# A change to a kernel

A Trainium2 kernel in raw Bass. Each change is traced through the code before it is run; then its result is given, and at the end why.

## The inputs

From the reference program:

~~~python
D_MODEL = 1024
BATCH = 1
SEQ = 512
DEPTH = 1
N_HEADS = 8
HEAD_DIM = 64
ATTN_WIDTH = N_HEADS * HEAD_DIM
MOBA_BLOCK = 256
MOBA_TOPK = 3
Q_CHUNK = 128
POOL_WINDOWS = (2, 4, 8, 16)
N_POOL_GROUPS = len(POOL_WINDOWS)
POOL_WIDTH = D_MODEL // 2
POOL_GROUP_IN = POOL_WIDTH // N_POOL_GROUPS
POOL_GROUP_OUT = D_MODEL // N_POOL_GROUPS
N_BRANCHES = 2
IN_PROJ_WIDTH = 3 * ATTN_WIDTH + POOL_WIDTH + N_BRANCHES * D_MODEL
N_EXPERT_GROUPS = 4
EXPERTS_PER_GROUP = 8
N_EXPERTS = N_EXPERT_GROUPS * EXPERTS_PER_GROUP
TOP_K_INNER = 2
EXPERT_HIDDEN = 256
N_ADA = 6
EPS = 1e-6
kernel_name = "hybrid_moba_pool_hiermoe_adaln"
_drawn_inputs = setup_inputs
def setup_inputs(seed: int = 0) -> dict:
    key = jax.random.key(seed)
    ks = jax.random.split(key, 24)
    f32 = jnp.float32
    L, D = DEPTH, D_MODEL
    def nrm(k, shape, s):
        return jax.random.normal(k, shape, f32) * s
    return {
        "x": nrm(ks[0], (BATCH, SEQ, D), 1.0),
        "c": nrm(ks[1], (BATCH, D), 1.0),
        "w_ada": nrm(ks[2], (L, D, N_ADA * D), 0.5 * D ** -0.5),
        "b_ada": nrm(ks[3], (L, N_ADA * D), 0.01),
        "norm1": 1.0 + nrm(ks[4], (L, D), 0.05),
        "w_in": nrm(ks[5], (L, D, IN_PROJ_WIDTH), D ** -0.5),
        "q_norm": 1.0 + nrm(ks[6], (L, HEAD_DIM), 0.05),
        "k_norm": 1.0 + nrm(ks[7], (L, HEAD_DIM), 0.05),
        "w_attn_up": nrm(ks[8], (L, ATTN_WIDTH, D), ATTN_WIDTH ** -0.5),
        "w_pool": nrm(ks[9], (L, N_POOL_GROUPS, POOL_GROUP_IN, POOL_GROUP_OUT), POOL_GROUP_IN ** -0.5),
        "pool_scale": 1.0 + nrm(ks[10], (L, D), 0.1),
        "w_out": nrm(ks[11], (L, D, D), D ** -0.5),
        "norm2": 1.0 + nrm(ks[12], (L, D), 0.05),
        "w_router_g": nrm(ks[13], (L, D, N_EXPERT_GROUPS), D ** -0.5),
        "b_router_g": nrm(ks[14], (L, N_EXPERT_GROUPS), 0.01),
        "w_router_e": nrm(ks[15], (L, D, N_EXPERTS), D ** -0.5),
        "b_router_e": nrm(ks[16], (L, N_EXPERTS), 0.01),
        "w1": nrm(ks[17], (L, N_EXPERT_GROUPS, EXPERTS_PER_GROUP, D, EXPERT_HIDDEN), D ** -0.5),
        "w3": nrm(ks[18], (L, N_EXPERT_GROUPS, EXPERTS_PER_GROUP, D, EXPERT_HIDDEN), D ** -0.5),
        "w2": nrm(ks[19], (L, N_EXPERT_GROUPS, EXPERTS_PER_GROUP, EXPERT_HIDDEN, D), EXPERT_HIDDEN ** -0.5),
    }
def setup_inputs(seed=0):
    import zlib
    import numpy as np
    out = dict(_drawn_inputs(seed))
    spreads = {}
    factors = {'b_ada': 4.5,
     'norm1': 5.324,
     'q_norm': 8.0,
     'k_norm': 8.0,
     'pool_scale': 3.319,
     'norm2': 3.939,
     'b_router_g': 8.0,
     'b_router_e': 8.0}
    for name, (base, spread) in spreads.items():
        noise = np.random.default_rng([zlib.crc32(name.encode()), seed]).standard_normal(out[name].shape)
        drawn = base * np.exp(spread * noise) if base else spread * noise
        out[name] = __import__('jax').numpy.asarray(drawn.astype(out[name].dtype))
    for name, factor in factors.items():
        out[name] = (out[name] * factor).astype(out[name].dtype)
    return out
~~~

## The kernel

This version passes the check below. Parts that the changes do not touch are left out, as marked.

~~~python
from contextlib import ExitStack
import concourse.bass as bass
from concourse import mybir
F32 = mybir.dt.float32
F32R = mybir.dt.float32r
BF16 = mybir.dt.bfloat16
I32 = mybir.dt.int32
ALU = mybir.AluOpType
ACT = mybir.ActivationFunctionType
AX = mybir.AxisListType
P = 128
T, D = 512, 1024
TT, KT = T // P, D // P
# ... lines 14 to 27 left out
CH = 512
# ... lines 29 to 35 left out
def hybrid_trunk(nc, x, c, w_ada, b_ada, norm1, w_in, q_norm, k_norm, w_attn_up, w_pool, pool_scale, w_out,
# ... lines 37 to 52 left out
    with ctx:
# ... lines 54 to 57 left out
        bank = ctx.enter_context(nc.psum_tensor("bank", [P, 8, CH], F32))
        xs = sb("xs", [P, TT, D])
        hT_at = nc.sbuf_base
        hT = sb("hT", [P, KT, T])
# ... lines 62 to 80 left out
        cols = sb("cols", [P, 12, KT])
# ... lines 82 to 85 left out
        cth = cols[:, 10, :]
# ... lines 87 to 104 left out
        hH = nc.alloc_sbuf_tensor_at("hT_high", [P, KT, T], F32R, offset=arena_at + 4 * 4096)
        wHL = nc.alloc_sbuf_tensor_at("w_in_parts", [P, 2, 2, KT, P], F32R, offset=late_at + 4 * 4096)
        wH, wL = wHL[:, 0], wHL[:, 1]
        cH = nc.alloc_sbuf_tensor_at("w_in_chunk_high", [P, KT, CH], F32R, offset=late_at + 4 * 8192)
# ... lines 109 to 133 left out
        AR = arena[:, :]
        OU = late[:, 0:8192]
        MG = late[:, 8192:12288]
        mergedT = MG.rearrange("p (k t) -> p k t", k=KT)
        slot = [carve(AR, 0, 4096), OU[:, 0:4096], OU[:, 4096:8192], carve(AR, 4096, 4096),
# ... lines 139 to 150 left out
        rows = [acc[:, n % 2, CH * (n // 2):CH * (n // 2 + 1)] for n in range(4)]
        sqbuf = probs[:, 0, 0, :]
        xn = MG.rearrange("p (t d) -> p t d", t=TT)
        xn2 = hT[:, :, :].rearrange("p a b -> p (a b)").rearrange("p (t d) -> p t d", t=TT)
# ... lines 155 to 161 left out
        HT = hT[:, :, :].rearrange("p a b -> p (a b)")
# ... lines 163 to 177 left out
        mod_cols = cols[:, 10:12, :]
# ... lines 179 to 229 left out
        CHUNKS = [("ada", 1, 0), ("ada", 0, 0), ("in", 0), ("ada", 1, 1), ("ada", 0, 1), ("in", 1), ("ada", 2, 0),
# ... lines 231 to 235 left out
        ADA_NOW = [k for k in CHUNKS[:5] if k[0] == "ada"]
        ADA = [k for k in CHUNKS[5:] if k[0] == "ada"]
        IN = [k for k in CHUNKS if k[0] == "in"]
        UNITS = 4 * len(IN)
        U_K, U_V, U_P, U_GP, U_GA = 4, 8, 12, 16, 24
        def slot_of(k):
            return SLOT[at[k]]
        def turn_of(k):
            return SLOT[:at[k] + 1].count(slot_of(k))
        STEPS = HP * TT
        slot_loaded = [sem(f"slot_loaded{i}") for i in range(5)]
# ... lines 247 to 261 left out
        xT_ready = sem("xT_ready")
        hT_dve = sem("hT_dve")
        hT_act = sem("hT_act")
        ada_used = sem("ada_used")
        ada_rows_done = sem("ada_rows_done")
        ada_rows_out = sem("ada_rows_out")
        ada_cols_done = sem("ada_cols_done")
# ... lines 269 to 273 left out
        cH_used = sem("cH_used")
        cH_ready = sem("cH_ready")
        cL_ready = sem("cL_ready")
        hT_used = sem("hT_used")
        hH_ready = sem("hH_ready")
# ... lines 279 to 285 left out
        unit_done = sem("unit_done")
# ... lines 287 to 374 left out
        C_, N1, N2, PS, BA = 0, 1, 2, 3, 4
# ... lines 376 to 379 left out
        def overflow_blocks(eng, n, body, before=None, after=None):
# ... lines 381 to 396 left out
        SIDE = ([("g1", 0), ("g1", 1), ("cols", 1)] + [("B", m) for m in range(KT)]
                + [("cols", 0), ("g2", 0), ("g2", 1)] + [("A", m) for m in range(KT)])
# ... lines 399 to 401 left out
            if n == 1:
                return 6
            return 7 if n < FIRST_A or (n - FIRST_A) % 2 == 0 else 6
        def unit_bank(u):
            return u if u < U_K else u % 2
        def unit_weights(u):
            w = slot[slot_of(IN[u // 4])].rearrange("p (k n) -> p k n", k=KT)
            return w[:, :, P * (u % 4):P * (u % 4 + 1)]
        def drained(eng, u):
            if u < U_V:
                eng.wait_ge(unit_drained_dve, u + 1)
            else:
                eng.wait_ge(unit_drained_act, u - U_V + 1)
        @block.sync
        def _(sp):
            sp.dma_start(cols[:, C_, :], c.rearrange("b (p k) -> (b p) k", k=KT)).then_inc(c_loaded, 16)
            for n, k in enumerate(CHUNKS):
                if n == 1:
                    for t in range(TT):
                        sp.dma_start(xs[:, t, :], x_v[t]).then_inc(x_loaded[t], 16)
                if n >= 5:
                    before = [m for m in range(n) if SLOT[m] == SLOT[n]]
                    old = CHUNKS[before[-1]] if before else None
                    if old is None:
                        pass
                    elif old[0] == "in":
                        units = 4 * (IN.index(old) + 1)
                        if units <= U_K:
                            sp.wait_ge(unit_done, units)
                        elif units <= U_P:
# ... lines 432 to 439 stand in the diff
                    sp.wait_ge(side_done, len(SIDE))
                if k in ADA_NOW:
                    a = D * k[1] + CH * k[2]
                    src = ada_v[:, :, a:a + CH]
                    dst = slot[SLOT[n]].rearrange("p (k n) -> p k n", k=KT)
                elif k[0] == "ada":
                    src = ada_v[:, 4 * k[2]:4 * k[2] + 4, D * k[1]:D * (k[1] + 1)]
                    dst = slot[SLOT[n]].rearrange("p (k n) -> p k n", k=4)
                elif k[0] == "in":
                    src = win_v[:, :, CH * k[1]:CH * (k[1] + 1)]
                    dst = slot[SLOT[n]].rearrange("p (k n) -> p k n", k=KT)
                    if k == IN[0]:
                        sp.dma_start(dst[:, 0:KT // 2], src[:, 0:KT // 2]).then_inc(first_half_loaded, 16)
                        continue
                elif k[0] == "up":
                    src = wup_v
                    dst = slot[SLOT[n]].rearrange("p (k n) -> p k n", k=HP)
                else:
                    src = wout_v[:, :, CH * k[1]:CH * (k[1] + 1)]
                    dst = slot[SLOT[n]].rearrange("p (k n) -> p k n", k=KT)
                sp.dma_start(dst, src).then_inc(slot_loaded[SLOT[n]], 16)
                if k == ADA_NOW[-1]:
                    n0 = at[IN[0]]
                    sp.dma_start(slot[SLOT[n0]].rearrange("p (k n) -> p k n", k=KT)[:, KT // 2:KT],
                                 win_v[:, KT // 2:KT, 0:CH]).then_inc(slot_loaded[SLOT[n0]], 16)
            sp.wait_ge(side_drained, len(SIDE))
            def load13(e, s):
                sp.dma_start(w13[s][:, 0].rearrange("p k f -> p (k f)"), w1_v[e]).then_inc(w13_loaded[s], 16)
                sp.dma_start(w13[s][:, 1].rearrange("p k f -> p (k f)"), w3_v[e]).then_inc(w13_loaded[s], 16)
            def load13_half(e, s, half):
# ... lines 470 to 571 left out
        def _(pe):
            mm = nc.tensor.matmul
            def chunk_here(k):
                pe.wait_ge(slot_loaded[slot_of(k)], 16 * turn_of(k))
            def x_transposes(ks, t):
                for k in ks:
                    last = nc.tensor.transpose(bank[:, k, P * t:P * (t + 1)],
                                               xn[:, t, P * k:P * (k + 1)], ident[:, :])
                last.then_inc(xT_ready, 1)
            def unit_half(u, h):
                ch = IN[u // 4]
                w = slot[slot_of(ch)].rearrange("p (k n) -> p k n", k=KT)
                if u == 0 and h == 0:
                    pe.wait_ge(first_half_loaded, 16)
                elif u == 0:
                    chunk_here(ch)
                elif u >= U_K and h == 0:
                    if u >= U_P:
                        pe.wait_ge(wL_ready, u - U_P + 1)
                    drained(pe, u - 2)
                m = P * (u % 4)
                for k in range(4 * h, 4 * h + 4):
                    if u == 0:
                        pe.wait_ge(hT_act if k % 2 else hT_dve, k // 2 + 1)
                    if u == U_K:
                        pe.wait_ge(hL_ready, k + 1)
                    if u in (U_K, U_V):
                        pe.wait_ge(cL_ready, KT * (u // 4 - 1) + k + 1)
                    if u < U_K:
                        last = mm(bank[:, unit_bank(u), :], hT[:, k, m:m + P], w[:, k, :], start=k == 0, stop=k == 7)
                        if u == U_K - 1 and k < KT - 1:
                            last.then_inc(hT_used, 1)
                    elif u < U_P:
                        mm(bank[:, u % 2, :], hH[:, k, m:m + P], cH[:, k, :], start=k == 0, stop=False)
                        mm(bank[:, u % 2, :], hH[:, k, m:m + P], cL[:, k, :], start=False, stop=False)
                        last = mm(bank[:, u % 2, :], hL[:, k, m:m + P], cH[:, k, :], start=False, stop=k == 7)
                        if u == U_V - 1 and k < KT - 1:
                            last.then_inc(cH_used, 1)
                    else:
                        b = u % 2
                        mm(bank[:, b, :], wH[:, b, k, :], hH[:, k, :], start=k == 0, stop=False)
                        mm(bank[:, b, :], wH[:, b, k, :], hL[:, k, :], start=False, stop=False)
                        last = mm(bank[:, b, :], wL[:, b, k, :], hH[:, k, :], start=False, stop=k == 7)
                if h == 1:
                    last.then_inc(unit_done, 1)
            def qk_transposes(u):
                pe.wait_ge(unit_drained_dve, u + 1)
                if u >= 2:
                    pe.wait_ge(qkT_drained, u - 1)
                for j in range(HP):
                    last = nc.tensor.transpose(bank[:, 4 + u % 2, P * j:P * (j + 1)],
                                               qn[:, u % 2, P * j:P * (j + 1)], ident[:, :])
                last.then_inc(qkT_ready, 1)
# ... lines 625 to 661 left out
            def side(*k):
# ... lines 663 to 666 left out
                elif n == FIRST_A + 1:
                    pe.wait_ge(attn_drained, STEPS)
                elif n > 1:
# ... lines 670 to 674 left out
                elif k[0] == "B":
# ... lines 676 to 681 left out
                elif k[0] == "cols":
# ... lines 683 to 690 left out
                    if m == 0:
                        pe.wait_ge(side_drained, n)
                    pe.wait_ge(aL_ready, HP + m + 1)
                    uH, uL = up_parts(m)
                    for kk in range(HP):
                        mm(bank[:, b, :], uH[:, kk, :], aH[:, kk, :], start=kk == 0, stop=False)
                        mm(bank[:, b, :], uH[:, kk, :], aL[:, kk, :], start=False, stop=False)
                        last = mm(bank[:, b, :], uL[:, kk, :], aH[:, kk, :], start=False, stop=kk == HP - 1)
                last.then_inc(side_done, 1)
            def ada_rows(n):
                w = slot[slot_of(ADA_NOW[n])].rearrange("p (k n) -> p k n", k=KT)
                chunk_here(ADA_NOW[n])
                for k in range(KT):
                    r = 32 * (k % 4)
                    last = mm(bank[r:r + 32, 7, :], c32[:, k, :], w[:, k, :],
                              start=k < 4, stop=k >= KT - 4, tile_position=(0, r))
                last.then_inc(ada_rows_done, 1)
            def ada_columns(n):
                pe.wait_ge(ada_rows_out, n + 1)
                c = 8 * (n % 2) + 4 * (n // 2)
                for m in range(KT // 2):
                    last = mm(bank[:, 6, c + m:c + m + 1], rows[n][:, P * m:P * (m + 1)], ones[:, 0:1],
                              start=True, stop=True)
                last.then_inc(ada_cols_done, 1)
            def keep_warm(count, b, first=0, n=CH):
                for _ in range(count):
                    mm(bank[:, b, first:first + n], ident[:, :], g2b[:, 0:n] if n > P else ones[:, 0:n],
                       start=True, stop=True)
            pe.wait_ge(c_silu, 1)
            ada_rows(0)
# ... lines 721 to 743 stand in the diff
            for u in range(UNITS):
                a = u - U_P
                if 0 <= a < STEPS:
                    scores(a)
                if u >= U_K:
                    unit_half(u, 0)
# ... lines 750 to 757 stand in the diff
                    side("g1", 0)
                    side("g1", 1)
                if u == 12:
                    side("cols", 1)
                if U_GP + 1 <= u <= U_GA:
                    side("B", u - 1 - U_GP)
                if u == U_GA + 1:
                    side("cols", 0)
                if u in (27, 29):
                    side("g2", (u - 27) // 2)
            for m in range(KT):
                side("A", m)
            def project(t, h):
                n = t + TT * h
                if n >= 2:
                    pe.wait_ge(yo_drained, n - 1)
                ts = slice(P * t, P * (t + 1))
                for k in range(KT):
                    if t == 0:
                        pe.wait_ge(oL_ready, KT * h + k + 1)
                    mm(bank[:, n % 2, :], mH[:, k, ts], w_out_high(h, k), start=k == 0, stop=False)
                    mm(bank[:, n % 2, :], mH[:, k, ts], oL[:, h, k, :], start=False, stop=False)
                    last = mm(bank[:, n % 2, :], mL[:, k, ts], w_out_high(h, k), start=False, stop=k == KT - 1)
                last.then_inc(yo_done, 1)
            def h2_transposes(t):
                pe.wait_ge(xn2_ready, t + 1)
                if t >= 2:
                    pe.wait_ge(h2T_dve, t - 1)
                    pe.wait_ge(h2T_act, t - 1)
                for k in range(KT):
# ... lines 788 to 863 left out
            def first_rows(ks):
                for k in ks:
# ... lines 866 to 1007 left out
                for k in range(KT):
                    r = slice(SLOTS * (k % 2), SLOTS * (k % 2 + 1))
                    last = mm(bank[r, 2, :].rearrange("p (w f) -> p w f", w=2), xgT[0][:, k, 0:SLOTS],
                              w13[0][:, :, k, :], start=k < 2, stop=k >= KT - 2)
                last.then_inc(x_ab, 1)
                pe.wait_ge(x_ab_drained, b + 1)
                for w in range(2):
                    for ft in range(FT):
                        last = mm(bank[:, 4, SLOTS * (2 * w + ft):SLOTS * (2 * w + ft + 1)],
                                  absb[:, 0, F * w + ft:F * (w + 1):FT], fold[:, :], start=True, stop=True)
                last.then_inc(x_st, 1)
                pe.wait_ge(x_hid, b + 1)
                for ft in range(FT):
                    for h in range(2):
                        last = mm(bank[0:SLOTS, 6 + h, :], hid[:, 0, ft, :],
                                  w2s[0][ft][:, CH * h:CH * (h + 1)], start=ft == 0, stop=ft == FT - 1)
                last.then_inc(x_y, 1)
            overflow_blocks(pe, counts[0], overflow)
        @block.scalar
        def _(act):
            sc = nc.scalar
            act.dma_start(vecs[0:KT, :], norm1.rearrange("b (k p) -> (b k) p", p=P)).then_inc(small_loaded, 16)
            act.dma_start(vecs[KT:32, :], b_ada.rearrange("l (k p) -> (l k) p", p=P)[0:32 - KT]).then_inc(small_loaded, 16)
            act.dma_start(cols[:, N2, :], norm2.rearrange("b (p k) -> (b p) k", k=KT)).then_inc(small_loaded, 16)
            act.dma_start(cols[:, BA:BA + 6, :], bada_v).then_inc(small_loaded, 16)
            for h in range(2):
                r = slice(HD * h, HD * (h + 1))
                act.dma_start(qkg[r, 0:1], q_norm.rearrange("a (p b) -> (a p) b", b=1)).then_inc(small_loaded, 16)
                act.dma_start(qkg[r, 1:2], k_norm.rearrange("a (p b) -> (a p) b", b=1)).then_inc(small_loaded, 16)
            act.wait_ge(c_loaded, 16)
            sc.activation(cth, cols[:, C_, :], ACT.Tanh, scale=0.5).then_inc(cact_ready, 1)
# ... lines 1039 to 1049 stand in the diff
                if a >= 2:
                    act.wait_ge(PT_ready, a - 1)
                for h in range(2):
                    sc.activation(probs[:, a % 2, h, 0:n], bank[:, 2 + h, 0:n], ACT.Exp,
                                  bias=st[:, 18 + h + 4 * (a % 2):19 + h + 4 * (a % 2)],
                                  accum_out=st[:, 28 + h + 4 * (a % 2):29 + h + 4 * (a % 2)]).then_inc(probs_raw, 1)
            def attend_pt(a):
                n = P * (a % TT + 1)
                act.wait_ge(PT_ready, a + 1)
                if a >= 2:
                    act.wait_ge(attn_ready, a - 1)
                sc.copy(PT[:, a % 2].rearrange("p h k q -> p h (k q)")[:, :, 0:n],
                        bank[:, 4:6, 0:n]).then_inc(PT_drained, 1)
            def attend_out(a):
                act.wait_ge(attn_ready, a + 1)
                sc.copy(attnT[:, a // TT, P * (a % TT):P * (a % TT + 1)],
                        bank[:, 6, P * (a % 4):P * (a % 4 + 1)]).then_inc(attn_drained, 1)
            def weights_high(u):
                k = IN[u // 4]
                if u < U_P + 2:
                    act.wait_ge(ada_used, 4)
                else:
                    act.wait_ge(unit_done, u - 1)
                act.wait_ge(slot_loaded[slot_of(k)], 16 * turn_of(k))
                sc.copy(wH[:, u % 2], unit_weights(u)).then_inc(wH_ready, 1)
            def up_high(m):
                if m < 4:
                    act.wait_ge(unit_done, UNITS - 1 + m // 2)
                else:
                    act.wait_ge(side_done, side_no[("A", m - 4)] + 1)
                if m == 0:
                    act.wait_ge(slot_loaded[slot_of(("up",))], 16 * turn_of(("up",)))
                wu = slot[slot_of(("up",))].rearrange("p (k n) -> p k n", k=HP)
                uH, _ = up_parts(m)
                sc.copy(uH, wu[:, :, P * m:P * (m + 1)]).then_inc(aH_ready, 1)
            for u in range(UNITS):
# ... lines 1086 to 1108 stand in the diff
                    attend_pt(a - 1)
                if u == UNITS - 1:
                    up_high(0)
                    up_high(1)
                act.wait_ge(unit_done, u + 1)
                if u == 0:
                    act.dma_start(g1b[:, :], b_ada[0, 2 * D:3 * D].partition_broadcast(P)).then_inc(g_bias_loaded, 16)
                    act.dma_start(g2b[:, :], b_ada[0, 5 * D:6 * D].partition_broadcast(P)).then_inc(g_bias_loaded, 16)
                if u < U_V:
                    if u >= 1:
                        act.wait_ge(qk_var, u)
                    sc.activation(sqbuf, bank[:, unit_bank(u), :], ACT.Square).then_inc(qk_sq, 1)
                elif u < U_P:
                    sc.copy(vt[:, u - U_V, :], bank[:, u % 2, :]).then_inc(unit_drained_act, 1)
                elif u < U_GP:
                    sc.copy(pT[:, u - U_P, :], bank[:, u % 2, :]).then_inc(unit_drained_act, 1)
                else:
                    m = (u - U_GP) % KT
                    to = m if u >= U_GA else m % 2
                    if u == U_GA + 6:
                        act.wait_ge(y_zeroed, 16)
                    if U_GP + 2 <= u <= U_GA:
                        act.wait_ge(side_drained, side_no[("B", min(m - 2 if u < U_GA else 7, 7))] + 1)
                    sc.activation(sg[:, to, :], bank[:, u % 2, :], ACT.Tanh, scale=0.5).then_inc(unit_drained_act, 1)
                if 0 <= a - 2 < STEPS:
                    attend_out(a - 2)
                if a - 2 == STEPS - 1:
                    act.wait_ge(attn_drained, STEPS)
                    for kk in range(HP):
                        sc.copy(aH[:, kk, :], attnT[:, kk, :]).then_inc(aH_ready, 1)
            def out_weights_high(h, ks):
                k_ = ("out", h)
                act.wait_ge(slot_loaded[slot_of(k_)], 16 * turn_of(k_))
                w = slot[slot_of(k_)].rearrange("p (k n) -> p k n", k=KT)
                for k in ks:
                    sc.copy(w_out_high(h, k), w[:, k, :]).then_inc(oH_ready, 1)
            def merged_high(m):
                act.wait_ge(side_drained, side_no[("A", m)] + 1)
                sc.copy(mH[:, m, :], mergedT[:, m, :]).then_inc(mH_ready, 1)
# ... lines 1148 to 1159 left out
            def square(t):
                act.wait_ge(yo_drained, TT + t + 1)
                if t == 0:
                    act.wait_ge(unit_done, UNITS)
                sc.activation(xn2[:, t, :], xs[:, t, :], ACT.Square,
                              accum_out=st[:, 8 + t:9 + t]).then_inc(x_sq, 1)
            def modulate(t):
# ... lines 1167 to 1172 left out
                for k in range(1, KT, 2):
                    last = sc.activation(h2T[:, t % 2, k, :],
# ... lines 1175 to 1183 left out
            sc.activation(gexp, gdif, ACT.Exp).then_inc(exp_out, 1)
            act.wait_ge(exp_in, 2)
            sc.activation(edif, edif, ACT.Exp).then_inc(exp_out, 1)
            def modulate_gathered(q):
# ... lines 1188 to 1191 left out
                for k in range(KT // 2, KT):
# ... lines 1193 to 1197 left out
                    last = sc.activation(xgT_of(q)[:, k, :], src, ACT.Identity,
                                         bias=ab2[:, 1, k:k + 1], scale=ab2[:, 0, k:k + 1])
                last.then_inc(xgT_act, 1)
            def hidden_tanh(q):
# ... lines 1202 to 1204 left out
                sc.activation(hs[q % 2], bank[:, 2 + q % 2, 0:F], ACT.Tanh, scale=0.5).then_inc(th_ready, 1)
            def hidden_copy(q):
# ... lines 1207 to 1209 left out
                sc.copy(hidT[:, q % 2].rearrange("p f s -> p (f s)"),
                        bank[:, 4 + q % 2, 0:FT * P]).then_inc(hid_ready, 1)
            def step(q):
                if q == 0:
                    modulate_gathered(1)
                elif q < PAIRS - 2:
# ... lines 1216 to 1225 left out
            def y_high(i, h):
                w = slice(CH * h, CH * (h + 1))
                act.wait_ge(*((y_drained, STORED + 1) if i == 0 else (y_last, h + 1)))
                sc.copy(yHL[:, i, 0, w], ysb[(STORED + i) % 3][:, w]).then_inc(yH_ready, 1)
# ... lines 1230 to 1240 left out
            def overflow(b):
                act.wait_ge(x_ab, b + 1)
                sc.copy(absb[:, 0, :], bank[:, 2, :]).then_inc(x_ab_drained, 1)
                act.wait_ge(x_st, b + 1)
                sc.activation(th[:, 0].rearrange("p f s -> p (f s)"), bank[:, 4, 0:FT * SLOTS],
# ... lines 1246 to 1248 left out
        def _(dve):
            v = nc.vector
            count = [0]
            def link(ins):
                count[0] += 1
                ins.then_inc(chain, 1)
                dve.wait_ge(chain, count[0])
            def ada(i, steps=range(4)):
# ... lines 1257 to 1259 left out
                w = slot[slot_of(k)].rearrange("p (k n) -> p k n", k=4)
                if steps[0] == 0:
                    dve.wait_ge(slot_loaded[slot_of(k)], 16 * turn_of(k))
                    if half == 0 and part == 4:
                        dve.wait_ge(side_done, 2)
                    if half == 0 and part == 5:
                        dve.wait_ge(side_done, side_no[("cols", 1)] + 1)
                for kk in steps:
                    cc = cols[:, C_, 4 * half + kk:4 * half + kk + 1]
                    if half == 0 and kk == 0:
                        ins = v.tensor_scalar(acc[:, b, :], w[:, kk, :], cc, None, ALU.mult)
                    else:
                        ins = v.scalar_tensor_tensor(out=acc[:, b, :], in0=w[:, kk, :], scalar=cc,
                                                     in1=acc[:, b, :], op0=ALU.mult, op1=ALU.add)
                    if kk < 3:
                        link(ins)
                if steps[-1] == 3:
                    ins.then_inc(ada_used, 1)
                    dve.wait_ge(ada_used, i + 1)
            v.memset(PR[:, 1024:1280], 0.0)
            dve.wait_ge(cact_ready, 1)
            link(v.scalar_tensor_tensor(out=cols[:, C_, :], in0=cth, scalar=1.0, in1=cols[:, C_, :],
                                        op0=ALU.add, op1=ALU.mult))
            link(v.tensor_scalar(c32[:, :, 0], cols[:, C_, :], 0.5, None, ALU.mult))
            ins = v.tensor_scalar(cols[:, C_, :], cols[:, C_, :], 0.5, None, ALU.mult)
            ins.then_inc(c_silu, 1)
            dve.wait_ge(c_silu, 1)
            dve.wait_ge(ada_rows_done, 1)
            v.tensor_copy(rows[0], bank[:, 7, :]).then_inc(ada_rows_out, 1)
            dve.wait_ge(x_sq, TT)
            v.tensor_scalar(st[:, 4:8], st[:, 0:4], 1.0 / D, EPS, ALU.mult, ALU.add).then_inc(x_var, 1)
            dve.wait_ge(x_rstd, 1)
            for t in range(TT):
                v.tensor_scalar(xn[:, t, :], xs[:, t, :], st[:, 12 + t:13 + t], None, ALU.mult).then_inc(xn_ready, 1)
            dve.wait_ge(ada_rows_done, 2)
            v.tensor_copy(rows[1], bank[:, 7, :]).then_inc(ada_rows_out, 1)
            dve.wait_ge(small_loaded, 16 * SMALL)
            link(v.tensor_scalar(qkg[:, 0:1], qkg[:, 0:1], HD ** -0.5, None, ALU.mult))
            def norm_cols(src, nrow, dst, jb_scale, jb_shift, done):
                link(v.tensor_tensor(dst[:, 1, :], src[:, 8:16], cols[:, BA + jb_shift, :], ALU.add))
                link(v.tensor_tensor(dst[:, 0, :], src[:, 0:8], cols[:, BA + jb_scale, :], ALU.add))
                v.scalar_tensor_tensor(out=dst[:, 0, :], in0=dst[:, 0, :], scalar=1.0, in1=cols[:, nrow, :],
                                       op0=ALU.add, op1=ALU.mult).then_inc(done, 1)
# ... lines 1303 to 1311 stand in the diff
                if n % 2 == 0:
                    link(v.tensor_tensor(ab1[:, 0, w], bank[:, 6, w], cols[:, BA + 1, w], ALU.add))
                    v.scalar_tensor_tensor(out=ab1[:, 0, w], in0=ab1[:, 0, w], scalar=1.0, in1=cols[:, N1, w],
                                           op0=ALU.add, op1=ALU.mult).then_inc(ab1_ready, 1)
                else:
                    v.tensor_tensor(ab1[:, 1, w], bank[:, 6, 8 + w.start:8 + w.stop], cols[:, BA, w],
                                    ALU.add).then_inc(ab1_ready, 1)
            def modulated(ks, ready):
                dve.wait_ge(ab1_ready, ready)
                for k in ks:
                    dve.wait_ge(xT_ready, 4 if k < 6 else 12)
                    v.tensor_scalar(hT[:, k, :], bank[:, k, :], ab1[:, 0, k:k + 1], ab1[:, 1, k:k + 1],
                                    ALU.mult, ALU.add).then_inc(hT_dve, 1)
# ... lines 1325 to 1333 stand in the diff
                w = slot[slot_of(IN[i])].rearrange("p (k n) -> p k n", k=KT)
                for k in ks:
                    dve.wait_ge(cH_ready, KT * (i - 1) + k + 1)
                    v.tensor_tensor(cL[:, k, :], w[:, k, :], cH[:, k, :].bitcast(F32),
                                    ALU.subtract).then_inc(cL_ready, 1)
            def weights_low(u):
                dve.wait_ge(wH_ready, u - U_P + 1)
                v.tensor_tensor(wL[:, u % 2], unit_weights(u), wH[:, u % 2].bitcast(F32),
                                ALU.subtract).then_inc(wL_ready, 1)
            def qk_norm(u):
                b = u % 2
                dve.wait_ge(qk_sq, u + 1)
                v.tensor_reduce(ss[:, b, 0, :], sqbuf.rearrange("p (h d) -> p h d", h=HEADS), AX.X,
                                ALU.add).then_inc(chain, 1)
                count[0] += 1
                dve.wait_ge(chain, count[0])
                v.tensor_scalar(ss[:, b, 0, :], ss[:, b, 0, :], 1.0 / HD, EPS, ALU.mult, ALU.add).then_inc(qk_var, 1)
            def qk_scale(u):
                b = u % 2
                dve.wait_ge(qk_rstd, u + 1)
                if u >= 2:
                    dve.wait_ge(qkT_ready, u - 1)
                v.tensor_tensor(qn[:, b, :].rearrange("p (h d) -> p h d", h=HEADS),
                                bank[:, unit_bank(u), :].rearrange("p (h d) -> p h d", h=HEADS),
                                ss[:, b, 1, :].unsqueeze(2).broadcast_to([P, HEADS, HD]),
                                ALU.mult).then_inc(unit_drained_dve, 1)
            def qk_gain(u):
                dve.wait_ge(qkT_ready, u + 1)
                dst = (qT if u < 4 else kT)[:, :, P * (u % 4):P * (u % 4 + 1)]
                g = qkg[:, 0:1] if u < 4 else qkg[:, 1:2]
                v.tensor_scalar(dst, bank[:, 4 + u % 2, :].rearrange("p (j q) -> p j q", j=HP), g, None,
                                ALU.mult).then_inc(qkT_drained, 1)
# ... lines 1366 to 1381 left out
            def side(*k):
# ... lines 1383 to 1386 left out
                    g = (g1b if k[0] == "g1" else g2b)[:, CH * k[1]:CH * (k[1] + 1)]
                    dve.wait_ge(g_bias_loaded, 32)
                    v.tensor_tensor(g, bank[:, b, :], g, ALU.add).then_inc(side_drained, 1)
                elif k[0] == "cols":
                    r = slice(64 * k[1], 64 * (k[1] + 1))
                    v.tensor_copy(mod_rows[r], bank[r, b, :]).then_inc(side_drained, 1)
                elif k[0] == "B":
                    m = k[1]
                    if m == 0:
                        dve.wait_ge(xT_ready, 12)
                        dve.wait_ge(late_loaded, 16 * LATE)
                        link(v.tensor_scalar(cols[:, PS, :], cols[:, PS, :], 0.5, None, ALU.mult))
                    dve.wait_ge(unit_drained_act, U_GP - U_V + m + 1)
                    link(v.tensor_scalar(mergedT[:, m, :], bank[:, b, :], cols[:, PS, m:m + 1], None, ALU.mult))
                    v.scalar_tensor_tensor(out=mergedT[:, m, :], in0=sg[:, m % 2, :], scalar=1.0,
                                           in1=mergedT[:, m, :], op0=ALU.add, op1=ALU.mult).then_inc(side_drained, 1)
                else:
                    m = k[1]
                    dve.wait_ge(unit_drained_act, U_GA - U_V + m + 1)
                    link(v.scalar_tensor_tensor(out=sg[:, m, :], in0=sg[:, m, :], scalar=1.0, in1=bank[:, b, :],
                                                op0=ALU.add, op1=ALU.mult))
                    v.scalar_tensor_tensor(out=mergedT[:, m, :], in0=sg[:, m, :], scalar=0.5, in1=mergedT[:, m, :],
                                           op0=ALU.mult, op1=ALU.add).then_inc(side_drained, 1)
            def rows_low(ks):
                for k in ks:
                    if k < KT - 1:
                        dve.wait_ge(hT_used, k + 1)
                    else:
                        dve.wait_ge(unit_done, U_K)
                    dve.wait_ge(hH_ready, k + 1)
# ... lines 1417 to 1424 stand in the diff
                a = u - U_P
                if u == U_K - 1:
                    rows_low(range(4, KT))
                if u == U_V - 1:
# ... lines 1429 to 1447 stand in the diff
                if u == 13:
                    side("cols", 1)
                if u == UNITS - 1:
                    dve.wait_ge(mod_moved, 32)
                    norm_cols(mod_cols.rearrange("p v k -> p (v k)"), N2, ab2, 4, 3, ab2_ready)
                if U_GP + 2 <= u <= U_GA + 1:
                    side("B", u - 2 - U_GP)
                if u == U_GA + 2:
                    side("cols", 0)
                if u in (28, 30):
                    side("g2", (u - 28) // 2)
                if U_P <= u + 1 < UNITS:
                    weights_low(u + 1)
                if 0 <= a < STEPS:
                    attend_norm(a)
                for steps in ADA_AT.get(u, ()):
                    ada(*steps)
            def out_weights_low(h, ks):
                w = slot[slot_of(("out", h))].rearrange("p (k n) -> p k n", k=KT)
                for k in ks:
                    dve.wait_ge(oH_ready, KT * h + k + 1)
                    v.tensor_tensor(oL[:, h, k, :], w[:, k, :], w_out_high(h, k).bitcast(F32),
                                    ALU.subtract).then_inc(oL_ready, 1)
            def merged_low(m):
                dve.wait_ge(mH_ready, m + 1)
                v.tensor_tensor(mL[:, m, :], mergedT[:, m, :], mH[:, m, :].bitcast(F32),
                                ALU.subtract).then_inc(mL_ready, 1)
            for m in range(KT):
                side("A", m)
                if m >= 1:
# ... lines 1478 to 1802 left out
        def _(pool):
            g = nc.gpsimd
            count = [0]
            def link(ins):
                count[0] += 1
                ins.then_inc(pool_link, 1)
                pool.wait_ge(pool_link, count[0])
# ... lines 1810 to 1846 left out
            pool.wait_ge(slot_loaded[1], 32)
            pool.dma_start(cols[:, PS, :], pool_scale.rearrange("b (m p) -> (b p) m", p=P),
# ... lines 1849 to 1853 left out
            for u in range(U_V):
# ... lines 1855 to 1860 left out
            for gi, w in enumerate(WINDOWS):
                pool.wait_ge(unit_drained_act, U_P - U_V + gi + 1)
# ... lines 1863 to 1875 left out
            pool.wait_ge(side_drained, side_no[("cols", 0)] + 1)
# ... lines 1877 to 1883 left out
            wu = slot[slot_of(("up",))].rearrange("p (k n) -> p k n", k=HP)
# ... lines 1885 to 1951 left out
~~~

## The check

Each version is built for the chip and then run in the instruction-level simulator with its race detector on. The run must end, and the outputs must be finite and agree with the reference within bounds. A version can fail by a data race, a semaphore race, a deadlock, NaN or inf, wrong values, a read of memory that it has not written, or a refusal by the build. The simulator fills memory that was never written with NaN and refuses most reads of bytes that still belong to an earlier tile.

## Change 1, to the kernel above

~~~diff
--- before.py
+++ after.py
@@ -432,8 +432,10 @@
                             sp.wait_ge(cL_ready, KT * IN.index(old))
                         else:
                             sp.wait_ge(wL_ready, units - U_P)
+                    elif old in ADA_NOW[:2]:
+                        sp.wait_ge(ada_rows_done, ADA_NOW.index(old) + 1)
                     elif old in ADA_NOW:
-                        sp.wait_ge(ada_rows_done, ADA_NOW.index(old) + 1)
+                        sp.wait_ge(ada_rows_out, ADA_NOW.index(old) + 1)
                     else:
                         sp.wait_ge(ada_used, ADA.index(old) + 1)
                 if k == ("out", 1):
@@ -721,23 +723,21 @@
             pe.wait_ge(consts_ready, 1)
             keep_warm(16, 6, P, P)
             ada_columns(0)
-            ada_rows(1)
             for t in range(TT):
                 pe.wait_ge(xn_ready, t + 1)
                 x_transposes(range(6), t)
+            ada_rows(1)
             ada_columns(1)
             pe.wait_ge(small_loaded, 16 * SMALL)
             mm(bank[:, 6, 16:48], vecs, ident[0:32, 0:32], start=True, stop=True).then_inc(vecs_ready, 1)
             unit_half(0, 0)
-            ada_rows(2)
-            unit_half(1, 0)
-            ada_columns(2)
-            ada_rows(3)
-            unit_half(2, 0)
-            ada_columns(3)
             for t in range(TT):
                 x_transposes([7], t)
+            unit_half(1, 0)
+            unit_half(2, 0)
+            ada_columns(2)
             unit_half(3, 0)
+            ada_columns(3)
             pe.wait_ge(ab1_ready, 4)
             for t in range(TT):
                 x_transposes([6], t)
@@ -750,8 +750,8 @@
                 if 0 <= a - 1 < STEPS:
                     prob_transposes(a - 1)
                 unit_half(u, 1)
-                if 1 <= u <= U_V:
-                    qk_transposes(u - 1)
+                if 2 <= u <= U_V + 1:
+                    qk_transposes(u - 2)
                 if 0 <= a - 2 < STEPS:
                     pv(a - 2)
                 if u == 10:
@@ -1039,11 +1039,34 @@
             for t in range(TT):
                 act.wait_ge(x_loaded[t], 16)
                 sc.activation(xn[:, t, :], xs[:, t, :], ACT.Square, accum_out=st[:, t:t + 1]).then_inc(x_sq, 1)
-            for k in range(1, KT, 2):
+            def modulated(k):
                 act.wait_ge(ab1_ready, 2 if k < 4 else 4)
                 act.wait_ge(xT_ready, 4 if k < 6 else 8)
                 sc.activation(hT[:, k, :], bank[:, k, :], ACT.Identity, bias=ab1[:, 1, k:k + 1],
                               scale=ab1[:, 0, k:k + 1]).then_inc(hT_act, 1)
+            def rows_high(ks):
+                act.wait_ge(hT_dve, ks[-1] // 2 + 1)
+                act.wait_ge(hT_act, ks[-1] // 2 + 1)
+                act.wait_ge(ada_rows_out, 4)
+                for k in ks:
+                    sc.copy(hH[:, k, :], hT[:, k, :]).then_inc(hH_ready, 1)
+            def chunk_high(i):
+                act.wait_ge(slot_loaded[slot_of(IN[i])], 16 * turn_of(IN[i]))
+                if i == 1:
+                    act.wait_ge(xT_ready, 12)
+                w = slot[slot_of(IN[i])].rearrange("p (k n) -> p k n", k=KT)
+                for k in range(KT):
+                    if i == 2 and k < KT - 1:
+                        act.wait_ge(cH_used, k + 1)
+                    elif i == 2:
+                        act.wait_ge(unit_done, U_V)
+                    sc.copy(cH[:, k, :], w[:, k, :]).then_inc(cH_ready, 1)
+            modulated(1)
+            modulated(3)
+            rows_high(range(0, 4))
+            modulated(5)
+            modulated(7)
+            chunk_high(1)
             def attend_exp(a):
                 n = P * (a % TT + 1)
                 act.wait_ge(negmax_ready, a + 1)
@@ -1086,23 +1109,10 @@
                 a = u - U_P
                 if U_P <= u + 1 < UNITS:
                     weights_high(u + 1)
-                if u in (1, U_V - 1):
-                    c_ = 1 if u == 1 else 2
-                    act.wait_ge(slot_loaded[slot_of(IN[c_])], 16 * turn_of(IN[c_]))
-                    if c_ == 1:
-                        act.wait_ge(xT_ready, 12)
-                    w = slot[slot_of(IN[c_])].rearrange("p (k n) -> p k n", k=KT)
-                    for k in range(KT):
-                        if c_ == 2 and k < KT - 1:
-                            act.wait_ge(cH_used, k + 1)
-                        elif c_ == 2:
-                            act.wait_ge(unit_done, U_V)
-                        sc.copy(cH[:, k, :], w[:, k, :]).then_inc(cH_ready, 1)
-                if u == 2:
-                    act.wait_ge(hT_dve, 4)
-                    act.wait_ge(ada_rows_done, 4)
-                    for k in range(KT):
-                        sc.copy(hH[:, k, :], hT[:, k, :]).then_inc(hH_ready, 1)
+                if u == 1:
+                    rows_high(range(4, KT))
+                if u == U_V - 1:
+                    chunk_high(2)
                 if 0 <= a < STEPS:
                     attend_exp(a)
                 if 0 <= a - 1 < STEPS:
@@ -1303,9 +1313,16 @@
             dve.wait_ge(vecs_ready, 1)
             v.tensor_copy(cols[:, N1, :], bank[:, 6, 16:24])
             link(v.tensor_copy(cols[:, BA:BA + 2, :], bank[:, 6, 24:40].rearrange("p (v k) -> p v k", v=2)))
-            def row_parts(n):
-                dve.wait_ge(ada_rows_done, n + 1)
-                v.tensor_copy(rows[n], bank[:, 7, :]).then_inc(ada_rows_out, 1)
+            def row_sums(n):
+                w = slot[slot_of(ADA_NOW[n])].rearrange("p (k n) -> p k n", k=KT)
+                dve.wait_ge(slot_loaded[slot_of(ADA_NOW[n])], 16 * turn_of(ADA_NOW[n]))
+                link(v.tensor_scalar(rows[n], w[:, 0, :], cols[:, C_, 0:1], None, ALU.mult))
+                for k in range(1, KT):
+                    ins = v.scalar_tensor_tensor(out=rows[n], in0=w[:, k, :], scalar=cols[:, C_, k:k + 1],
+                                                 in1=rows[n], op0=ALU.mult, op1=ALU.add)
+                    if k < KT - 1:
+                        link(ins)
+                ins.then_inc(ada_rows_out, 1)
             def scales(n):
                 w = slice(4 * (n // 2), 4 * (n // 2 + 1))
                 dve.wait_ge(ada_cols_done, n + 1)
@@ -1325,9 +1342,10 @@
             scales(0)
             scales(1)
             modulated((0, 2), 2)
-            row_parts(2)
+            row_sums(2)
+            row_sums(3)
+            dve.wait_ge(ada_cols_done, 4)
             scales(2)
-            row_parts(3)
             scales(3)
             modulated((4, 6), 4)
             def chunk_low(i, ks):
@@ -1417,8 +1435,8 @@
                     v.tensor_tensor(hL[:, k, :], hT[:, k, :], hH[:, k, :].bitcast(F32),
                                     ALU.subtract).then_inc(hL_ready, 1)
             early, later = range(0, 2), range(2, 4)
-            ADA_STEPS = {4: (0, early), 5: (0, later)}
-            ADA_AT = {8: [(1, early), (1, later)], 9: [(2, early), (2, later)], 10: [(3, early), (3, later)],
+            ADA_STEPS = {4: (0, early), 5: (0, later), 7: (1, early)}
+            ADA_AT = {8: [(1, later)], 9: [(2, early), (2, later)], 10: [(3, early), (3, later)],
                       11: [(4, early)], 12: [(4, later)], 16: [(5, early)],
                       17: [(5, later)], 20: [(6, early)], 21: [(6, later)], 24: [(7, early)], 25: [(7, later)]}
             for u in range(UNITS):
@@ -1429,19 +1447,19 @@
                     chunk_low(2, range(4, KT))
                 if 0 <= a < STEPS:
                     attend_max(a)
-                if 1 <= u <= 8:
-                    qk_gain(u - 1)
+                if 2 <= u <= U_V + 1:
+                    qk_gain(u - 2)
                 if u < U_V:
                     qk_norm(u)
                     if u in ADA_STEPS:
                         ada(*ADA_STEPS[u])
+                    if u in (0, 1):
+                        chunk_low(1, range(4 * u, 4 * u + 4))
                     if u == U_K - 2:
                         rows_low(range(0, 4))
                     if u == U_V - 2:
                         chunk_low(2, range(0, 4))
                     qk_scale(u)
-                if u in (0, 1):
-                    chunk_low(1, range(4 * u, 4 * u + 4))
                 if u == 11:
                     side("g1", 0)
                     side("g1", 1)
~~~

### Trace

1. The hunks in order.
 - SP: the release wait for ADA_NOW[2:] moves from `ada_rows_done` to `ada_rows_out`.
 - PE prologue: `ada_rows(1)` moves after the transposes to banks 0-5. `ada_rows(2)` and `ada_rows(3)` go. The bank 7 transposes move earlier, and `ada_columns(2)`/`(3)` are placed between the unit halves (banks 0-3, column sums in bank 6).
 - PE loop: `qk_transposes` lags by 2.
 - ACT prologue: `modulated`, `rows_high(0..3)` and `chunk_high(1)` run before the loop.
 - ACT loop: `rows_high(4..7)` at u=1, `chunk_high(2)` at u=7.
 - DVE: `row_parts` becomes `row_sums`, which reads slots and `cols` and writes `rows`.
 - DVE prologue: both sums, then `ada_cols_done` 4, then the scales.
 - DVE loop: `ada(1, early)` at u=7, `qk_gain` lags by 2, and `chunk_low(1)` comes before `qk_scale`.

2. Does `row_sums` give the same modulation? It forms sum over k of w[p,k,n]*silu(c)[p,k]. `cols[:, C_, :]` holds silu after the second 0.5 multiply, and DVE waits `c_silu`. The old matmul spread the same contraction over four 32-row groups. `ada_columns` sums all 128 partitions against `ones`, so either form gives the total. Operands are [P,512] tensors with a [P,1] scalar, the form `ada` uses. Each step from k=0 to 6 goes through `link`; k=7 increments `ada_rows_out`. The same-engine read-after-write that the Trainium skill on the Vector engine warns about is therefore covered by a wait.

3. `rows[2]` is acc[:,0,512:1024] and `rows[3]` is acc[:,1,512:1024], disjoint from rows 0 and 1. `ada(0)` at u=4 overwrites acc only after DVE passed `dve.wait_ge(ada_cols_done, 4)`, so the PE reads are finished.

4. Counts. `ada_rows_done` now ends at 2; printed waits on it are 1 and 2 (SP index+1 is at most 2). `ada_rows_out` is incremented by DVE alone, four times in order. Where an old chunk is ADA_NOW[2] or ADA_NOW[3], SP waits for its index + 1 (3 or 4), after the DVE slot reads. Any wait on `ada_rows_done` in omitted lines cannot be judged.

5. Bank 7. `ada_rows(1)` overwrites it after `ada_columns(0)`, which waits `ada_rows_out` 1, so the first copy is out. `x_transposes([7], t)` comes after `ada_columns(1)`, which waits 2, so the second copy is out. No later `ada_rows` writes there. `xT_ready` runs 4, 8, 12, with 8 still meaning bank 7, as `modulated(7)` needs.

6. Bank 6: can PE write columns while DVE reads it? DVE reads after `vecs_ready`, then in scales(0) and scales(1). `ada_columns(2)` waits `ada_rows_out` 3, later than those reads on DVE; their results also signal or link before the sums. `ada_columns(3)` could have met scales(2), but `dve.wait_ge(ada_cols_done, 4)` now precedes it. The transposes to bank 6 wait `ab1_ready` 4, after all scale reads. That suspicion is closed by the added wait.

7. Banks 0-3. unit_half(0,0) waits `hT_dve` 1, `hT_act` 1, `hT_dve` 2, `hT_act` 2 for k=0..3. After it banks 0-3 have been read and hT[0..3] written, so units 1, 2 and 3 may write banks 1, 2 and 3. Each first matmul has start=True in its own bank.

8. Prologue cycle? ACT in `rows_high(range(0, 4))` needs `hT_dve` 2, `hT_act` 2 and `ada_rows_out` 4. DVE reaches row_sums(3) with `xT_ready` 4 and the DMAs, nothing from ACT beyond earlier work. PE needs ACT only for hT_act 2, incremented before. Then `ab1_ready` 4, `xT_ready` 12, and `chunk_high(1)` proceeds. IN[1]'s load waits at most on an ADA_NOW release, which is also independent of ACT's block. No cycle.

9. hH bytes: offset 4*4096 in the arena is slot[3]. Could a reader remain? The PE readers of ADA_NOW[0:2] precede DVE's `ada_rows_done` waits, and row_sums(2), (3) precede `ada_rows_out` 4; both lie before the first copy. IN[0] cannot sit there, as the old copy at u=2 preceded unit 3's use of it. SLOT is left out, but IN[1] in slot 3 would likewise have collided with the old copy. hH_ready still climbs 1..8 in k order.

10. cH lies on MG, the bytes of xn. `chunk_high(1)` waits `xT_ready` 12, the last PE read of xn. cL follows each `cH_ready`. Moving `chunk_low(1)` before `qk_scale` drops only the preceding qk_rstd wait; cL's place is in omitted lines, yet `cH_ready` carries `ada_rows_out` 4 and the transposes. hL writes wait `hT_used` (for k=7 `unit_done` 4) and `hH_ready` for each k, as before.

11. Q/K lag, by hand. PE u=2: qk_transposes(0) waits `unit_drained_dve` 1, from DVE u=0. DVE u=2: qk_gain(0) waits `qkT_ready` 1, and qk_scale(2) the same before reusing qn[0]. PE u=3: unit_half(3,1) gives `unit_done` 4, freeing rows_low(4..7) at DVE u=3. PE u=4: drained(2) comes from DVE u=2, and qk_transposes(2) waits `qkT_drained` 1, gain(0). Banks 4 and 5 alternate safely.

12. Middle and last. DVE u=6 chunk_low(2,0..3) needs cH_ready 12: ACT u=7 with cH_used 4 from unit_half(7,0), which needs drained(5) from DVE u=5 only. DVE u=7 needs cH_ready 16, hence unit_done 8, before qk_transposes(5) on PE. PE u=9: transposes(7) waits drain 8 and `qkT_drained` 6, from gain(5) at DVE u=7. DVE u=9 runs gain(7). All eight are covered and precede scores at u=12.

13. `ada(1, early)` at u=7: does its load depend on later DVE work? Printed releases for early slots are unit_done 4, cL_ready 8 or 16, ada_rows and ada_used 1; all are met by chunk_low at the start of u=7. ada(1, later) follows at u=8; its continuation reads acc after `link`. The exact CHUNKS tail is left out, though the old u=8 position needed the same load with no qk_scale(7) release involved.

14. Weighing: no fault found. The riskiest access is the early hH write over slot[3], closed by `act.wait_ge(ada_rows_out, 4)`; next is bank 6, closed by the `ada_cols_done` 4 wait. Residual risk lies in omitted slot maps and waits. The forecast is a pass.

Verdict before the run: it passes the check (chance of passing: 85 in 100).

### Result

The version passed the check.

## Why change 1 passed

A near version failed with a data race:

~~~text
RaceCondition: Single-core race (core 0)
READ(hT) without proper synchronization with prior op WRITE(hT) which is Activation instruction #14, but this READ is only synchronized with Activation instructions through #13.
Prior Instruction I-3084 : ACT Activation wait:S[xT_ready]>=4 out=[dt.float32@hT_set+512:[[4096, 128], [1, 512]]] in=[dt.float32@bank_set+512:[[4096, 128], [1, 512]], dt.float32@ab1_set+9:[[16, 128], [1, 1]], dt.float32@ab1_set+1:[[16, 128], [1, 1]], 0] func=ActivationFunctionType.Identity  update:S[hT_act]++1
[cut]
~~~

From that version to this one:

~~~diff
--- before.py
+++ after.py
@@ -1047,4 +1047,5 @@
             def rows_high(ks):
                 act.wait_ge(hT_dve, ks[-1] // 2 + 1)
+                act.wait_ge(hT_act, ks[-1] // 2 + 1)
                 act.wait_ge(ada_rows_out, 4)
                 for k in ks:
@@ -1344,4 +1345,5 @@
             row_sums(2)
             row_sums(3)
+            dve.wait_ge(ada_cols_done, 4)
             scales(2)
             scales(3)
~~~

The easiest break is the hoisted ACT copy `sc.copy(hH[:, k, :], hT[:, k, :])`. For k = 1 and 3 it reads rows that ACT itself has just written in `modulated(1)` and `modulated(3)`.

`act.wait_ge(hT_act, ks[-1] // 2 + 1)` waits for 2 in `rows_high(range(0, 4))` and for 4 in `rows_high(range(4, KT))`, so both writes have completed first. The message asks that a read be synchronized with the earlier write; that this holds within one engine follows if the reader is this ACT copy. The Trainium skill on VectorE says the same of same-engine reads, and there also reports a stale ScalarE accumulator read.

The near version lacks this line. Its message names the write at `hT_set+512`, which is `hT[:, 1, :]`, with `update:S[hT_act]++1`. The reader is cut off; it is likely the k = 1 copy.

In the earlier kernel the copy ran at u == 2. ACT had already passed `unit_done` for units 0 and 1, and PE's unit 0 had waited for `hT_act` up to 4.

The other differing line, `dve.wait_ge(ada_cols_done, 4)`, keeps DVE's reads of bank 6 in `scales(2)` behind PE's `ada_columns(3)`. The message says nothing about it; no run of a version lacking only that line is shown. The Trainium skill forbids two engines in one bank and quadrant at once.

On a chip. No chip run of this version is shown, and a pass in the simulator leaves that open.

The trace in hindsight. The forecast was right. Step 6 closed one real risk, bank 6, with the `ada_cols_done` wait. The other was not closed: step 8 used `hT_act` 2 only to rule out a cycle, and step 9 asked only about the bytes that hH overwrites. Neither asked whether ACT's own write of hT had completed before ACT read it, which is what the near version failed on.

Steps 4, 8, 9, 10 and 13 lean on left-out waits, slot maps or buffer places; step 8 does so without saying it, where it states what the load of IN[1] waits on. The pass settles those doubts for the simulator only.

To carry over. When a copy is moved up behind the same engine's own writes of its source, check for a wait on that engine's completion count, since a later wait through another engine may have been the only order before.
